# A change to a kernel

A Trainium2 kernel in Tile for eight cores. Each change is traced through the code before it is run; then its result is given, and at the end why.

## The inputs

From the reference program:

~~~python
D_MODEL = 1024
BATCH = 1
SEQ = 512
DEPTH = 1
HEAD_DIM = 64
N_HEADS_FOX = 8
N_HEADS_DIL = 8
D_FOX = N_HEADS_FOX * HEAD_DIM
D_DIL = N_HEADS_DIL * HEAD_DIM
D_MIX = D_FOX + D_DIL
D_PROJ = 3 * D_FOX + 3 * D_DIL + N_HEADS_FOX
DIL_PATTERNS = ((128, 1), (512, 4), (2048, 16))
BLOCK = 128
ROPE_THETA = 10000.0
N_GROUPS = 4
EXPERTS_PER_GROUP = 8
N_EXPERTS = N_GROUPS * EXPERTS_PER_GROUP
TOP_K_INNER = 2
D_EXPERT = 512
EPS = 1e-6
NEG = -1e30
FORGET_BIAS_INIT = 3.0
kernel_name = "hymba_fox_dilated_hmoe_block"
_drawn_inputs = setup_float32
def setup_float32(seed: int = 0) -> dict:
    key = jax.random.key(0)
    ks = jax.random.split(key, 20)
    f32 = jnp.float32
    def nrm(k, shape, scale):
        return jax.random.normal(k, shape, f32) * scale
    def gain(k, shape):
        return 1.0 + 0.02 * jax.random.normal(k, shape, f32)
    return {
        "x": jax.random.normal(ks[0], (BATCH, SEQ, D_MODEL), f32),
        "norm_mix": gain(ks[1], (DEPTH, D_MODEL)),
        "w_in": nrm(ks[2], (DEPTH, D_MODEL, D_PROJ), D_MODEL ** -0.5),
        "b_forget": FORGET_BIAS_INIT + 0.1 * jax.random.normal(ks[3], (DEPTH, N_HEADS_FOX), f32),
        "q_norm_fox": gain(ks[4], (DEPTH, HEAD_DIM)),
        "k_norm_fox": gain(ks[5], (DEPTH, HEAD_DIM)),
        "q_norm_dil": gain(ks[6], (DEPTH, HEAD_DIM)),
        "k_norm_dil": gain(ks[7], (DEPTH, HEAD_DIM)),
        "out_norm_fox": gain(ks[8], (DEPTH, D_FOX)),
        "out_norm_dil": gain(ks[9], (DEPTH, D_DIL)),
        "w_out": nrm(ks[10], (DEPTH, D_MIX, D_MODEL), D_MIX ** -0.5),
        "norm_ffn": gain(ks[11], (DEPTH, D_MODEL)),
        "w_router_group": nrm(ks[12], (DEPTH, D_MODEL, N_GROUPS), D_MODEL ** -0.5),
        "b_router_group": nrm(ks[13], (DEPTH, N_GROUPS), 0.01),
        "w_router_expert": nrm(ks[14], (DEPTH, N_GROUPS, D_MODEL, EXPERTS_PER_GROUP), D_MODEL ** -0.5),
        "b_router_expert": nrm(ks[15], (DEPTH, N_GROUPS, EXPERTS_PER_GROUP), 0.01),
        "w_gate": nrm(ks[16], (DEPTH, N_EXPERTS, D_MODEL, D_EXPERT), D_MODEL ** -0.5),
        "w_up": nrm(ks[17], (DEPTH, N_EXPERTS, D_MODEL, D_EXPERT), D_MODEL ** -0.5),
        "w_down": nrm(ks[18], (DEPTH, N_EXPERTS, D_EXPERT, D_MODEL), D_EXPERT ** -0.5),
    }
def setup_float32(seed=0):
    import zlib
    import numpy as np
    out = dict(_drawn_inputs(seed))
    spreads = {}
    factors = {'q_norm_fox': 10.724,
     'k_norm_fox': 3.373,
     'q_norm_dil': 3.165,
     'k_norm_dil': 3.597,
     'out_norm_dil': 9.021,
     'b_router_group': 29.127,
     'b_router_expert': 25.109,
     'out_norm_fox': 7.506,
     'norm_ffn': 5.72}
    for name, (base, spread) in spreads.items():
        noise = np.random.default_rng([zlib.crc32(name.encode()), seed]).standard_normal(out[name].shape)
        drawn = base * np.exp(spread * noise) if base else spread * noise
        out[name] = __import__('jax').numpy.asarray(drawn.astype(out[name].dtype))
    for name, factor in factors.items():
        out[name] = (out[name] * factor).astype(out[name].dtype)
    return out
def setup_inputs():
    return {k: jnp.asarray(v).astype(jnp.bfloat16) for k, v in setup_float32(0).items()}
~~~

## The kernel

This version passes the check below.

~~~python
import numpy as np
import ml_dtypes
import concourse.bass as bass
import concourse.tile as tile
from concourse import mybir
F32 = mybir.dt.float32
BF16 = mybir.dt.bfloat16
FP16 = mybir.dt.float16
I32 = mybir.dt.int32
ALU = mybir.AluOpType
ACTF = mybir.ActivationFunctionType
AX = mybir.AxisListType
EPS = 1e-6
CAP = 64
ENG = mybir.EngineType
GROUPS = [list(range(8))]
def input_shard_spec():
    ax = ("core_a", "core_b", "hbm")
    return {
        "w_gate": (None, ax, None, None),
        "w_up": (None, ax, None, None),
        "w_down": (None, ax, None, None),
        "b_forget": (None, ax),
    }
def _tables():
    p = np.arange(128)[:, None]
    c = np.arange(128)[None, :]
    neg = np.float32(-1e30)
    def block(delta):
        d = delta * 128 + p - c
        m = ((d >= 0) & (d <= 128)).astype(np.float64) + ((d >= 0) & (d % 4 == 0)) + ((d >= 0) & (d % 16 == 0))
        return np.where(m > 0, np.log(np.maximum(m, 1)), neg).astype(np.float32)
    bd = np.concatenate([block(3), block(2), block(1), block(0)], axis=1)
    inv_freq = (1.0 / (np.float32(10000.0) ** (np.arange(0, 64, 2, dtype=np.float32) / np.float32(64)))).astype(np.float32)
    ang = (np.arange(512, dtype=np.float32)[:, None] * inv_freq[None, :]).astype(np.float32)
    cos = np.cos(ang.astype(np.float64)).astype(np.float32)
    sin = np.sin(ang.astype(np.float64)).astype(np.float32)
    cosf = np.concatenate([cos, cos], axis=1)
    sinf = np.concatenate([-sin, sin], axis=1)
    rope = np.stack([cosf, sinf], axis=1).reshape(4, 128, 2, 64).transpose(1, 0, 2, 3).reshape(128, 512)
    ident = np.eye(128, dtype=np.float32)
    tri = (p <= c).astype(np.float32)
    pair = ((p % 64) == (c % 64)).astype(np.float32) / 1024.0
    f32 = np.concatenate([ident, pair, tri, bd], axis=1)
    iota = np.broadcast_to(np.arange(1, CAP + 1, dtype=np.float32)[None], (128, CAP))
    cmask = np.where(c <= p, 0.0, neg)
    b16 = np.concatenate([ident, (p < c).astype(np.float32), np.ones((128, 128), np.float32), iota, cmask], axis=1)
    return np.ascontiguousarray(f32), np.ascontiguousarray(rope), b16.astype(ml_dtypes.bfloat16)
def kernel(tc, ins, outs):
    nc = tc.nc
    out = outs[0]
    f32_np, rope_np, b16_np = _tables()
    f32_dram = nc.inline_tensor(f32_np, "tabf")
    rope_dram = nc.inline_tensor(rope_np, "tabr")
    b16_dram = nc.inline_tensor(b16_np, "tabb")
    def ts(o, i, s1, op0, s2=None, op1=ALU.bypass, eng=None, **kw):
        return (eng or nc.vector).tensor_scalar(out=o, in0=i, scalar1=s1, scalar2=s2, op0=op0, op1=op1, **kw)
    def tt(o, a, b, op, eng=None):
        return (eng or nc.vector).tensor_tensor(out=o, in0=a, in1=b, op=op)
    def stt(o, a, s, b, op0, op1, **kw):
        return nc.vector.scalar_tensor_tensor(out=o, in0=a, scalar=s, in1=b, op0=op0, op1=op1, **kw)
    def act(o, i, f, **kw):
        return nc.scalar.activation(out=o, in_=i, func=f, **kw)
    def zipped(*lists):
        n = max(len(x) for x in lists)
        for i in range(n):
            for x in lists:
                for f in x[i * len(x) // n:(i + 1) * len(x) // n]:
                    f()
    with (
        tc.sbuf_pool(name="const", bufs=1) as cst,
        tc.sbuf_pool(name="wts", bufs=1) as wts,
        tc.sbuf_pool(name="work", bufs=1) as wk,
        tc.psum_pool(name="ps", bufs=2) as pp,
        tc.manual_schedule(engines={ENG.PE, ENG.Activation, ENG.DVE, ENG.Pool, ENG.SP}),
    ):
        def psum(tag, dt=F32, cols=512):
            return pp.tile([128, cols], dt, tag=tag, name="ps_" + tag)
        def rsqrt(dst, src, scale, eps, n, np_=128, tag=""):
            m = wk.tile([128, n], F32, name="rs_m" + tag)[:np_]
            y = wk.tile([128, n], F32, name="rs_y" + tag)[:np_]
            a = wk.tile([128, n], F32, name="rs_a" + tag)[:np_]
            return [
                lambda: ts(m, src, scale, ALU.mult, eps, ALU.add),
                lambda: ts(y.bitcast(I32), m.bitcast(I32), -0.5, ALU.mult, float(0x5F1FFFF9), ALU.add),
                lambda: tt(a, y, y, ALU.mult),
                lambda: stt(a, a, -0.703952253, m, ALU.mult, ALU.mult),
                lambda: stt(y, a, 0.703952253 * 2.38924456, y, ALU.add, ALU.mult),
                lambda: tt(a, y, y, ALU.mult),
                lambda: stt(a, a, -0.5, m, ALU.mult, ALU.mult),
                lambda: stt(dst, a, 1.5, y, ALU.add, ALU.mult),
            ]
        pid_v = nc.vector.partition_id()
        early = tc.sbuf_pool(name="early", bufs=1)
        ep = early.__enter__()
        x_sb = ep.tile([128, 4, 1024], BF16, name="x_sb")
        xv = ins["x"][0]
        for t in range(4):
            (nc.sync if t > 1 else nc.scalar).dma_start(out=x_sb[:, t, :], in_=xv[t * 128:(t + 1) * 128, :])
        pid_s = nc.sync.partition_id()
        warm = cst.tile([128, 1], F32, name="warm")
        nc.vector.memset(warm[:], 0.0)
        lf = wk.tile([128, 8], F32, name="lf")
        nc.vector.memset(lf[:, 4:5], 0.0)
        act(warm[:], warm[:], ACTF.Exp)
        w_sb = ep.tile([128, 8, 385], BF16, name="w_sb")
        wv = ins["w_in"][0]
        for g in range(2):
            src = wv[:, g * 1536:(g + 1) * 1536].rearrange("(p k) (j h c) -> p k j h c", p=128, j=3, h=8)
            dst = w_sb[:, :, 0:384].rearrange("p k (j g c) -> p k j g c", j=3, g=2)
            for j in range(3):
                nc.sync.dma_start(out=dst[:, :, j, g, :], in_=src[:, :, j, bass.ds(pid_s, 1), :].rearrange("p k h c -> p k (h c)"))
        nc.sync.dma_start(out=w_sb[:, :, 384:385], in_=wv[:, 3072:3080].rearrange("(p k) h -> p k h", p=128)[:, :, bass.ds(pid_s, 1)])
        tabb = cst.tile([128, b16_np.shape[1]], BF16, name="tabb_sb")
        nc.gpsimd.dma_start(out=tabb[:], in_=b16_dram[:, :])
        gmix = cst.tile([128, 8], BF16, name="gmix")
        nc.gpsimd.dma_start(out=gmix[:], in_=ins["norm_mix"][0].rearrange("(p k) -> p k", p=128))
        gqk = cst.tile([128, 4, 64], BF16, name="gqk")
        for i, n in enumerate(["q_norm_fox", "q_norm_dil", "k_norm_fox", "k_norm_dil"]):
            nc.gpsimd.dma_start(out=gqk[:, i, :], in_=ins[n][0].partition_broadcast(128))
        bfor = cst.tile([128, 1], BF16, name="bfor")
        nc.gpsimd.dma_start(out=bfor[:], in_=ins["b_forget"][0].partition_broadcast(128))
        rope_t = cst.tile([128, 512], F32, name="rope_t")
        nc.sync.dma_start(out=rope_t[:], in_=rope_dram[:, :])
        tabf = cst.tile([128, f32_np.shape[1]], F32, name="tabf_sb")
        nc.sync.dma_start(out=tabf[:], in_=f32_dram[:, :])
        wo = wts.tile([128, 8, 1024], BF16, name="wo")
        wov = ins["w_out"][0]
        nc.sync.dma_start(out=wo[0:64], in_=wov[0:512, :].rearrange("(r p) d -> p r d", p=64))
        nc.sync.dma_start(out=wo[64:128], in_=wov[512:1024, :].rearrange("(r p) d -> p r d", p=64))
        xr = cst.tile([128, 512], BF16, name="xr")
        xt = xv.rearrange("(t s p) d -> s t p d", t=4, s=8)
        for hf in range(2):
            for t in range(4):
                nc.sync.dma_start(
                    out=xr[hf * 64 + t * 16:hf * 64 + (t + 1) * 16, :],
                    in_=xt[bass.ds(pid_s, 1), t, :, hf * 512:(hf + 1) * 512].rearrange("s p d -> (s p) d"),
                )
        ones_f = cst.tile([128, 128], F32, name="ones_f")
        nc.gpsimd.memset(ones_f[:], 1.0)
        ident_h = cst.tile([128, 128], FP16, name="ident_h")
        nc.gpsimd.tensor_copy(ident_h[:], tabb[:, 0:128])
        gqk_f = cst.tile([128, 4, 64], F32, name="gqk_f")
        ts(gqk_f[:, 0:2, :], gqk[:, 0:2, :], 0.125, ALU.mult, eng=nc.gpsimd)
        nc.gpsimd.tensor_copy(gqk_f[:, 2:4, :], gqk[:, 2:4, :])
        bfor_f = cst.tile([128, 1], F32, name="bfor_f")
        nc.gpsimd.tensor_copy(bfor_f[:], bfor[:])
        gout = cst.tile([128, 8], BF16, name="gout")
        nc.gpsimd.dma_start(out=gout[0:64, :], in_=ins["out_norm_fox"][0].rearrange("(r p) -> p r", p=64))
        nc.gpsimd.dma_start(out=gout[64:128, :], in_=ins["out_norm_dil"][0].rearrange("(r p) -> p r", p=64))
        gffn = cst.tile([128, 512], BF16, name="gffn")
        for hf in range(2):
            nc.gpsimd.dma_start(out=gffn[hf * 64:(hf + 1) * 64, :], in_=ins["norm_ffn"][0][hf * 512:(hf + 1) * 512].partition_broadcast(64))
        gfr = cst.tile([128, 8], BF16, name="gfr")
        nc.gpsimd.dma_start(out=gfr[:].rearrange("p (q b) -> p q b", q=4), in_=ins["norm_ffn"][0].rearrange("(q p b) -> p q b", q=4, p=128))
        wr = cst.tile([128, 5, 4, 16], BF16, name="wr")
        nc.gpsimd.dma_start(out=wr[:, 4, :, 0:8], in_=ins["w_router_group"][0].rearrange("(q p b) g -> p q (b g)", q=4, p=128))
        for g in range(4):
            nc.gpsimd.dma_start(out=wr[:, g], in_=ins["w_router_expert"][0][g].rearrange("(q p b) e -> p q (b e)", q=4, p=128))
        br = cst.tile([64, 36], BF16, name="br")
        nc.gpsimd.dma_start(out=br[:, 0:4], in_=ins["b_router_group"][0].partition_broadcast(64))
        nc.gpsimd.dma_start(out=br[:, 4:36], in_=ins["b_router_expert"][0].rearrange("g e -> (g e)").partition_broadcast(64))
        wg, wu, wd = [], [], []
        LOADS = []
        for e in range(4):
            g_ = wts.tile([128, 8, 512], BF16, name=f"wg{e}")
            u_ = wts.tile([128, 8, 512], BF16, name=f"wu{e}")
            d_ = wts.tile([128, 4, 1024], BF16, name=f"wd{e}")
            LOADS.append((g_, ins["w_gate"][0][e]))
            LOADS.append((u_, ins["w_up"][0][e]))
            LOADS.append((d_, ins["w_down"][0][e]))
            wg.append(g_)
            wu.append(u_)
            wd.append(d_)
        def load_weights(lo, hi, hold=False):
            for i in range(lo, hi):
                w_, src = LOADS[i]
                if hold and i == lo:
                    nc.vector.memset(w_[0:1, 0, 0:1], 0.0)
                nc.sync.dma_start(out=w_[:], in_=src.rearrange("(k p) f -> p k f", p=128))
        load_weights(0, 5)
        ident = tabf[:, 0:128]
        pair_f = tabf[:, 128:256]
        tri_f = tabf[:, 256:384]
        bias_d = tabf[:, 384:896]
        rope = rope_t[:].rearrange("p (t s c) -> p t s c", t=4, s=2)
        ident_b = tabb[:, 0:128]
        tri_b = tabb[:, 128:256]
        ones_b = tabb[:, 256:384]
        iota_b = tabb[:, 384:384 + CAP]
        cmask_b = tabb[:, 384 + CAP:512 + CAP]
        gout_f = cst.tile([128, 8], F32, name="gout_f")
        nc.gpsimd.tensor_copy(gout_f[:], gout[:])
        gfr_f = cst.tile([128, 8], F32, name="gfr_f")
        nc.gpsimd.tensor_copy(gfr_f[:], gfr[:])
        wr_f = cst.tile([128, 8, 36], F32, name="wr_f")
        wrv = wr_f[:].rearrange("p (q b) z -> p q b z", q=4)
        gfv = gfr_f[:].rearrange("p (q b) -> p q b", q=4).unsqueeze(3)
        tt(wrv[:, :, :, 0:4], wr[:, 4, :, 0:8].rearrange("p q (b g) -> p q b g", b=2), gfv.to_broadcast([128, 4, 2, 4]), ALU.mult, nc.gpsimd)
        for g in range(4):
            tt(wrv[:, :, :, 4 + g * 8:12 + g * 8], wr[:, g].rearrange("p q (b e) -> p q b e", b=2), gfv.to_broadcast([128, 4, 2, 8]), ALU.mult, nc.gpsimd)
        br_f = cst.tile([64, 36], F32, name="br_f")
        nc.gpsimd.tensor_copy(br_f[:], br[:])
        ssx = wk.tile([128, 4], F32, name="ssx")
        junk = wk.tile([128, 1024], BF16, name="junk")
        junk2 = wk.tile([128, 1024], BF16, name="junk2")
        gmix_f = cst.tile([128, 8], F32, name="gmix_f")
        def ssx_dve(t):
            nc.vector.tensor_tensor_reduce(out=junk2[:], in0=x_sb[:, t, :], in1=x_sb[:, t, :], scale=1.0, scalar=0.0, op0=ALU.mult, op1=ALU.add, accum_out=ssx[:, t:t + 1])
        ssx_dve(0)
        nc.vector.tensor_copy(gmix_f[:], gmix[:])
        ssx_dve(2)
        rx = wk.tile([128, 4], F32, name="rx")
        epsx = wk.tile([128, 4], F32, name="epsx")
        xh = ep.tile([128, 8, 512], BF16, name="xh")
        xl = ep.tile([128, 8, 512], BF16, name="xl")
        xs = x_sb[:].rearrange("p t (c k) -> p t k c", k=8)
        XT = []
        for k2 in range(4):
            pt = psum("ac"[k2 % 2], BF16, 1024)
            XT.append(pt)
        for t in range(4):
            for k in range(8):
                nc.tensor.transpose(XT[k // 2][:, k % 2 * 512 + t * 128:k % 2 * 512 + (t + 1) * 128], xs[:, t, k, :], ident_b)
        for k in (0, 2, 4, 6, 1, 3, 5, 7):
            src = XT[k // 2][:, k % 2 * 512:(k % 2 + 1) * 512]
            act(xh[:, k, :], src, ACTF.Copy, scale=gmix_f[:, k:k + 1])
            stt(xl[:, k, :], src, gmix_f[:, k:k + 1], xh[:, k, :], ALU.mult, ALU.subtract)
        for t in (1, 3):
            act(junk[:], x_sb[:, t, :], ACTF.Square, accum_out=ssx[:, t:t + 1])
        ts(epsx[:], ssx[:], EPS / 1024, ALU.mult, EPS * EPS, ALU.add)
        vv = wk.tile([128, 4, 2, 64], F32, name="vv")
        fz = wk.tile([128, 4], F32, name="fz")
        F = ep.tile([128, 4, 4, 64], F32, name="F")
        H = ep.tile([128, 4, 640], FP16, name="H")
        T = ep.tile([128, 4, 5, 128], FP16, name="T")
        ssq = wk.tile([128, 4, 4], F32, name="ssq")
        rqk = wk.tile([128, 4, 4], F32, name="rqk")
        o_sb = wk.tile([128, 4, 130], F32, name="o_sb")
        ncum = ep.tile([128, 512], F32, name="ncum")
        PS, QN, AT = {}, {}, {}
        def project(t):
            ps = PS[t] = psum("bd"[t % 2])
            for k in (0, 2, 4, 6, 1, 3, 5, 7):
                nc.tensor.matmul(ps[:, 0:385], lhsT=xh[:, k, t * 128:(t + 1) * 128], rhs=w_sb[:, k, :], start=(k == 0), stop=False)
                nc.tensor.matmul(ps[:, 0:385], lhsT=xl[:, k, t * 128:(t + 1) * 128], rhs=w_sb[:, k, :], start=False, stop=(k == 7))
        def squares(t):
            QN[t] = ep.tile([128, 4, 64], F32, name=f"qn{t}", tag="qn", bufs=2)
            act(QN[t][:].rearrange("p j c -> p (j c)"), PS[t][:, 0:256], ACTF.Square)
        def evac(t):
            act(fz[:, t:t + 1], PS[t][:, 384:385], ACTF.Copy, scale=rx[:, t:t + 1])
            act(vv[:, t], PS[t][:, 256:384], ACTF.Copy, scale=rx[:, t:t + 1])
        def chain(t):
            return [
                lambda: nc.vector.tensor_reduce(out=ssq[:, t, :], in_=QN[t][:], axis=AX.X, op=ALU.add),
            ] + rsqrt(rqk[:, t, :], ssq[:, t, :], 1.0 / 64, epsx[:, t:t + 1], 4, tag=f"q{t}")
        def views(t):
            f = F[:, t]
            fd = f.rearrange("p (a b) c -> p a b c", b=2)[:, :, 1, :]
            h_ = H[:, t]
            qhi = h_[:, 0:384].rearrange("p (a b) -> p a b", b=192)[:, :, 0:64]
            khi = h_[:, 256:512].rearrange("p (a d c) -> p a d c", a=2, d=2)
            return f, fd, h_, qhi, khi
        def big(t):
            f, fd, h_, qhi, khi = views(t)
            t1 = ep.tile([128, 2, 64], F32, name=f"t1{t}", tag="t1", bufs=2)
            t2 = ep.tile([128, 2, 64], F32, name=f"t2{t}", tag="t2", bufs=2)
            def rot(hf):
                o = slice(hf * 32, hf * 32 + 32)
                s = slice(32 - hf * 32, 64 - hf * 32)
                tt(t2[:, :, o], fd[:, :, s], rope[:, t, 1, o].unsqueeze(1).to_broadcast([128, 2, 32]), ALU.mult)
            return [
            ] + [
                lambda j=j: stt(f[:, j, :], PS[t][:, j * 64:(j + 1) * 64], rqk[:, t, j:j + 1], gqk_f[:, j, :], ALU.mult, ALU.mult) for j in (1, 3, 0, 2)
            ] + [
                lambda: rot(0),
                lambda: rot(1),
                lambda: tt(t1[:], fd, rope[:, t, 0, :].unsqueeze(1).to_broadcast([128, 2, 64]), ALU.mult),
                lambda: tt(fd, t1[:], t2[:], ALU.add),
                lambda: (k_hi(t), nc.vector.tensor_copy(qhi, f[:, 0:2, :])),
                lambda: tt(h_[:, 64:192].rearrange("p (a c) -> p a c", a=2), f[:, 0:2, :], qhi, ALU.subtract),
                lambda: tt(h_[:, 512:640].rearrange("p (a c) -> p a c", a=2), f[:, 2:4, :], khi[:, :, 0, :], ALU.subtract),
            ]
        def k_hi(t):
            f, fd, h_, qhi, khi = views(t)
            nc.scalar.copy(khi, f[:, 2:4, :].unsqueeze(2).to_broadcast([128, 2, 2, 64]))
        def flip(t, copy):
            pt = psum("a", FP16, 1024)
            for j in range(5):
                nc.tensor.transpose(pt[:, j * 128:(j + 1) * 128], H[:, t, j * 128:(j + 1) * 128], ident_h[:])
            copy(T[:, t].rearrange("p j c -> p (j c)"), pt[:, 0:640])
        def score(t, g):
            n = (t + 1) * 128
            ps = psum("b")
            psv = ps[:, 0:n].rearrange("p (t c) -> p t c", c=128)
            rows = slice(g * 64, g * 64 + 64)
            nc.tensor.matmul(psv, lhsT=T[:, t, g, :], rhs=T[:, 0:t + 1, 2 + g, :], start=True, stop=False)
            nc.tensor.matmul(psv, lhsT=T[rows, t, g, :], rhs=T[rows, 0:t + 1, 4, :], start=False, stop=(g == 1))
            if g == 0:
                nc.tensor.matmul(ps[:, n - 128:n], lhsT=ident_b, rhs=cmask_b, start=False, stop=True)
            AT[t, g] = [ps]
        def lowest(t, g):
            n = (t + 1) * 128
            ps = AT[t, g][0]
            bias = bias_d[:, 512 - n:512] if g else ncum[:, 0:n]
            s = ep.tile([128, 512], F32, name=f"s{g}{t}", tag="s", bufs=3)
            mn = wk.tile([128, 1], F32, name=f"mn{g}{t}")
            nc.vector.tensor_tensor_reduce(out=s[:, 0:n], in0=ps[:, 0:n], in1=bias, scale=-1.0, scalar=3e38, op0=ALU.add, op1=ALU.min, accum_out=mn[:])
            AT[t, g] += [s, mn]
        def expo(t, g):
            n = (t + 1) * 128
            _, s, mn = AT[t, g]
            l = wk.tile([128, 1], F32, name=f"l{g}{t}")
            act(s[:, 0:n], s[:, 0:n], ACTF.Exp, scale=-1.0, bias=mn[:], accum_out=l[:])
            AT[t, g] += [l]
        def flip_p(t, g, copy):
            n = (t + 1) * 128
            s = AT[t, g][1]
            pt = psum("c")
            for k in range(t + 1):
                nc.tensor.transpose(pt[:, k * 128:(k + 1) * 128], s[:, k * 128:(k + 1) * 128], ident)
            pT = ep.tile([128, 512], F32, name=f"pT{g}{t}", tag="pT", bufs=2)
            copy(pT[:, 0:n], pt[:, 0:n])
            AT[t, g] += [pT]
        def pv(t, g):
            pT = AT[t, g][4]
            po = psum("d")
            for k in range(t + 1):
                nc.tensor.matmul(po[:, 0:64], lhsT=pT[:, k * 128:(k + 1) * 128], rhs=vv[:, k, g, :], start=(k == 0), stop=(k == t))
            AT[t, g] += [po]
        def out_o(t, g):
            l, po = AT[t, g][3], AT[t, g][5]
            o_ = o_sb[:, t, g * 64:(g + 1) * 64]
            rl = wk.tile([128, 1], F32, name=f"rl{g}{t}")
            nc.vector.reciprocal(rl[:], l[:])
            ts(o_, po[:, 0:64], rl[:], ALU.mult)
            nc.vector.tensor_tensor_reduce(out=junk2[:, 0:64], in0=o_, in1=o_, scale=1.0, scalar=0.0, op0=ALU.mult, op1=ALU.add, accum_out=o_sb[:, t, 128 + g:129 + g])
        def stir(n):
            pj = psum("c")
            for i in range(n):
                nc.tensor.matmul(pj[:], lhsT=ident_b, rhs=tabb[:, 0:512], start=True, stop=True)
        z = wk.tile([128, 4], F32, name="z")
        az = wk.tile([128, 4], F32, name="az")
        def gate_in():
            ts(z[:], fz[:], bfor_f[:], ALU.add)
            stt(az[:], z[:], -1.0, z[:], ALU.mult, ALU.max)
        def gate_log():
            act(az[:], az[:], ACTF.Exp, scale=-1.0)
            act(az[:], az[:], ACTF.Ln, bias=1.0)
        def gate_out():
            def add(t):
                tt(lf[:, 5 + t:6 + t], lf[:, 4 + t:5 + t], lf[:, t:t + 1], ALU.add)
            return [lambda: stt(lf[:, 0:4], z[:], 0.0, az[:], ALU.min, ALU.subtract), lambda: add(0), lambda: add(1), lambda: add(2)]
        def cumulate():
            pc = psum("a")
            for t in range(4):
                c_ = pc[:, t * 128:(t + 1) * 128]
                nc.tensor.matmul(c_, lhsT=lf[:, t:t + 1].to_broadcast([128, 128]), rhs=tri_f, start=True, stop=(t == 0))
                if t:
                    nc.tensor.matmul(c_, lhsT=lf[:, 4 + t:5 + t].to_broadcast([128, 128]), rhs=ones_f[:], start=False, stop=True)
            act(ncum[:], pc[:], ACTF.Copy, scale=-1.0)
        V, S = nc.vector.tensor_copy, nc.scalar.copy
        project(0)
        squares(0)
        zipped(rsqrt(rx[:], ssx[:], 1.0 / 1024, EPS, 4, tag="x"), chain(0))
        evac(0)
        project(1)
        squares(1)
        evac(1)
        zipped(big(0), chain(1))
        project(2)
        squares(2)
        flip(0, S)
        evac(2)
        zipped(big(1), chain(2))
        project(3)
        score(0, 1)
        squares(3)
        evac(3)
        gate_in()
        flip(1, S)
        lowest(0, 1)
        expo(0, 1)
        gate_log()
        score(1, 1)
        stir(2)
        flip_p(0, 1, S)
        pv(0, 1)
        stir(6)
        nop = [lambda: None]
        zipped(big(2), chain(3), nop * 5 + [lambda: lowest(1, 1)], nop * 12 + gate_out())
        act(warm[:], az[:, 0:1], ACTF.Exp)
        cumulate()
        flip(2, S)
        for f in big(3):
            f()
        expo(1, 1)
        score(2, 1)
        flip_p(1, 1, S)
        pv(1, 1)
        flip(3, V)
        lowest(2, 1)
        expo(2, 1)
        score(3, 1)
        out_o(0, 1)
        lowest(3, 1)
        flip_p(2, 1, S)
        expo(3, 1)
        out_o(1, 1)
        seq = [(2, 1), (3, 1), (3, 0), (2, 0), (1, 0), (0, 0)]
        for i in range(1, len(seq) + 1):
            if i + 1 < len(seq):
                score(*seq[i + 1])
                lowest(*seq[i + 1])
            pv(*seq[i - 1])
            if i < len(seq):
                flip_p(*seq[i], V if i in (1, 3, 5) else S)
            if i + 1 < len(seq):
                expo(*seq[i + 1])
            out_o(*seq[i - 1])
        early.__exit__(None, None, None)
        late = tc.sbuf_pool(name="late", bufs=1, reuse_waits="tile")
        lp = late.__enter__()
        ob = lp.tile([64, 8, 130], F32, name="ob")
        with tc.collective(replica_groups=GROUPS, shared_outs=[ob[:]], sems=1, stream="o") as cc:
            (recv,) = cc.sems
            inc = cc.remote_dma_broadcast_einops(
                ob[:], o_sb[:], remote_sem=recv, rearrange="R (S p) t f -> S (t p) R f", sizes={"S": 8, "p": 16})
            cc.wait_inc(recv, inc, acquire=[ob[:]])
        pw = [psum("b"), psum("d")]
        for c in range(2):
            for hf in range(2):
                nc.tensor.matmul(pw[c][hf * 64:(hf + 1) * 64, 0:256], lhsT=ident_b[:, hf * 64:(hf + 1) * 64], rhs=xr[:, c * 256:(c + 1) * 256], start=True, stop=False, skip_group_check=True)
        stir(14)
        sso = wk.tile([64, 2], F32, name="sso")
        nc.vector.tensor_reduce(out=sso[:], in_=ob[:, :, 128:130].rearrange("p r g -> p g r"), axis=AX.X, op=ALU.add)
        load_weights(5, 8, hold=True)
        rso = wk.tile([64, 2], F32, name="rso")
        for f in rsqrt(rso[:], sso[:], 1.0 / 512, EPS, 2, 64, tag="o"):
            f()
        oT = lp.tile([128, 8, 64], F32, name="oT")
        o_hi = lp.tile([128, 8, 64], FP16, name="o_hi")
        o_lo = lp.tile([128, 8, 64], FP16, name="o_lo")
        for q in range(2):
            r_ = slice(q * 4, q * 4 + 4)
            ts(ob[:, r_, 0:64], ob[:, r_, 0:64], rso[:, 0:1], ALU.mult)
            act(ob[:, r_, 64:128], ob[:, r_, 64:128], ACTF.Copy, scale=rso[:, 1:2])
        PO = []
        for q in range(2):
            pt = psum("a")
            PO.append(pt)
            for r in range(4):
                nc.tensor.transpose(pt[:, r * 64:(r + 1) * 64], ob[:, q * 4 + r, 0:128], ident[0:64, 0:64])
        for q in range(2):
            r_ = slice(q * 4, q * 4 + 4)
            tt(oT[:, r_], PO[q][:, 0:256].rearrange("p (r c) -> p r c", r=4), gout_f[:, r_].unsqueeze(2).to_broadcast([128, 4, 64]), ALU.mult)
            S(o_hi[:, r_], oT[:, r_])
            tt(o_lo[:, r_], oT[:, r_], o_hi[:, r_], ALU.subtract)
        h = wk.tile([128, 512], F32, name="h")
        ssh = wk.tile([128, 2], F32, name="ssh")
        mine = lp.tile([128, 512], BF16, name="mine")
        hT = wk.tile([128, 4, 128], F32, name="hTr")
        for c in range(2):
            for r0 in (0, 4):
                for src in (o_hi, o_lo):
                    for r in range(r0, r0 + 4):
                        for hf in range(2):
                            nc.tensor.matmul(pw[c][hf * 64:(hf + 1) * 64, 0:256], lhsT=src[:, r, :], rhs=wo[:, r, hf * 512 + c * 256:hf * 512 + (c + 1) * 256], start=False, stop=(r == 7 and src is o_lo), skip_group_check=True)
        pm = psum("a")
        PT = []
        for c in range(2):
            cs = slice(c * 256, (c + 1) * 256)
            S(h[:, cs], pw[c][:, 0:256])
            nc.vector.tensor_tensor_reduce(out=junk2[:, 0:256], in0=h[:, cs], in1=h[:, cs], scale=1.0, scalar=0.0, op0=ALU.mult, op1=ALU.add, accum_out=ssh[:, c:c + 1])
            tt(mine[:, cs], h[:, cs], gffn[:, cs], ALU.mult)
            pt = psum("c")
            hv = h[:, cs].rearrange("p (c b) -> p b c", b=2)
            for b in range(2):
                nc.tensor.transpose(pt[:, b * 128:(b + 1) * 128], hv[:, b, :], ident)
            PT.append(pt)
        for c in range(2):
            nc.tensor.matmul(pm[:, 0:1], lhsT=pair_f, rhs=ssh[:, c:c + 1], start=(c == 0), stop=(c == 1))
            S(hT[:, 2 * c:2 * c + 2].rearrange("p b c -> p (b c)"), PT[c][:, 0:256])
        pz = psum("d")
        for i in range(8):
            c, b, hf = i // 4, i // 2 % 2, i % 2
            nc.tensor.matmul(pz[0:64, 0:36], lhsT=hT[:, 2 * c + b, hf * 64:(hf + 1) * 64], rhs=wr_f[:, hf * 4 + c * 2 + b, :], start=(i == 0), stop=(i == 7))
        rh = wk.tile([128, 1], F32, name="rh")
        for f in rsqrt(rh[:], pm[:, 0:1], 1.0, EPS, 1, tag="h"):
            f()
        zr = wk.tile([64, 36], F32, name="zr")
        stt(zr[:], pz[0:64, 0:36], rh[0:64], br_f[:], ALU.mult, ALU.add)
        al = lp.tile([128, 8, 512], BF16, name="al")
        gall = lp.tile([128, 4, 33], F32, name="gall")
        comb = lp.tile([64, 33], F32, name="comb")
        nc.scalar.copy(comb[:, 32:33], rh[0:64])
        with tc.collective(replica_groups=GROUPS, shared_outs=[al[:], gall[:]], sems=2, stream="h") as cc:
            recv_h, recv_g = cc.sems
            inc_h = cc.remote_dma_broadcast_einops(
                al[:], mine[:], remote_sem=recv_h, repeat="R (q p) f -> S (R p) q f", sizes={"q": 8, "p": 16})
            mg = wk.tile([64, 1], F32, name="mg")
            nc.vector.tensor_reduce(out=mg[:], in_=zr[:, 0:4], axis=AX.X, op=ALU.max, negate=True)
            eg = wk.tile([64, 4], F32, name="eg")
            sg = wk.tile([64, 1], F32, name="sg")
            act(eg[:], zr[:, 0:4], ACTF.Exp, bias=mg[:], accum_out=sg[:])
            ng = wk.tile([64, 4], F32, name="ng")
            ts(ng[:], zr[:, 0:4], mg[:], ALU.add, 0.0, ALU.is_lt)
            zm = wk.tile([64, 4, 8], F32, name="zm")
            stt(zm[:], ng[:].unsqueeze(2).to_broadcast([64, 4, 8]), -1e30, zr[:, 4:36].rearrange("p (g e) -> p g e", g=4), ALU.mult, ALU.add)
            zmf = zm[:].rearrange("p g e -> p (g e)")
            top = wk.tile([64, 8], F32, name="top")
            nc.vector.max(top[:], zmf)
            dv = wk.tile([64, 1], F32, name="dv")
            tt(dv[:], top[:, 1:2], top[:, 0:1], ALU.subtract)
            e2 = wk.tile([64, 1], F32, name="e2")
            act(e2[:], dv[:], ACTF.Exp)
            act(warm[0:64], e2[:], ACTF.Silu)
            den = wk.tile([64, 1], F32, name="den")
            c1 = wk.tile([64, 32], F32, name="c1")
            ts(c1[:], zmf, top[:, 0:1], ALU.is_equal)
            c2 = wk.tile([64, 32], F32, name="c2")
            ts(c2[:], zmf, top[:, 1:2], ALU.is_equal)
            stt(den[:], e2[:], 1.0, sg[:], ALU.add, ALU.mult)
            g1 = wk.tile([64, 1], F32, name="g1")
            nc.vector.reciprocal(g1[:], den[:])
            stt(c1[:], c2[:], e2[:], c1[:], ALU.mult, ALU.add)
            ts(comb[:, 0:32], c1[:], g1[:], ALU.mult)
            inc_g = cc.remote_dma_broadcast_einops(
                gall[:], comb[:], remote_sem=recv_g, repeat="R (t p) f -> S (R p) t f", sizes={"t": 4, "p": 16})
            cc.wait_inc(recv_g, inc_g, acquire=[gall[:]])
            cc.wait_inc(recv_h, inc_h, acquire=[al[:]])
        stir(13)
        ga = wk.tile([128, 4, 4], F32, name="ga")
        nc.vector.tensor_copy(ga[:], gall[:, :, bass.ds(pid_v * 4, 4)])
        load_weights(8, 12, hold=True)
        m4 = wk.tile([128, 4, 4], BF16, name="m4")
        ts(m4[:], ga[:], 0.0, ALU.is_gt)
        pc = psum("a")
        m4f = m4[:].rearrange("p t e -> p (t e)")
        nc.tensor.matmul(pc[:, 0:16], lhsT=tri_b, rhs=m4f, start=True, stop=False, skip_group_check=True)
        for t in range(4):
            nc.tensor.matmul(pc[:, 4 * t + 4:20].rearrange("p (t e) -> p t e", e=4), lhsT=ones_b, rhs=m4[:, t, :].unsqueeze(1).to_broadcast([128, 4 - t, 4]), start=False, stop=(t == 3), skip_group_check=True)
        pos = wk.tile([128, 16], F32, name="pos")
        stt(pos[:], pc[:, 0:16], 1.0, m4f, ALU.add, ALU.mult)
        most = wk.tile([128, 1], F32, name="most")
        most_i = wk.tile([128, 1], I32, name="most_i")
        sel = lp.tile([128, 4, 4, CAP], BF16, name="sel")
        selg = lp.tile([128, 4, 4, CAP], BF16, name="selg")
        selr = lp.tile([128, 4, 4, CAP], BF16, name="selr")
        xg = lp.tile([128, 8, 4 * CAP], BF16, name="xg")
        def dispatch(extra=lambda: None):
            for t in range(4):
                tt(sel[:, t], iota_b.unsqueeze(1).to_broadcast([128, 4, CAP]), pos[:, t * 4:(t + 1) * 4].unsqueeze(2).to_broadcast([128, 4, CAP]), ALU.is_equal)
                act(selr[:, t].rearrange("p e c -> p (e c)"), sel[:, t].rearrange("p e c -> p (e c)"), ACTF.Copy, scale=gall[:, t, 32:33])
            extra()
            PG = [psum(t_) for t_ in "bdbd"]
            for t in range(4):
                for d in range(8):
                    ps = PG[d // 2]
                    nc.tensor.matmul(ps[:, d % 2 * 256:(d % 2 + 1) * 256], lhsT=al[:, d // 4 * 4 + t, d % 4 * 128:(d % 4 + 1) * 128], rhs=selr[:, t].rearrange("p e c -> p (e c)"), start=(t == 0 and d % 2 == 0), stop=(t == 3), skip_group_check=True)
            for d2 in range(4):
                (V if d2 % 2 else S)(xg[:, d2 * 2:d2 * 2 + 2, :], PG[d2][:].rearrange("p (d c) -> p d c", d=2))
            for t in range(4):
                tt(selg[:, t], sel[:, t], ga[:, t, :].unsqueeze(2).to_broadcast([128, 4, CAP]), ALU.mult)
        def count():
            nc.vector.tensor_reduce(out=most[:], in_=pc[:, 16:20], axis=AX.X, op=ALU.max)
            nc.vector.tensor_copy(most_i[:], most[:])
        y_sb = lp.tile([128, 2, 1024], BF16, name="y_sb", tag="ob")
        hx = lp.tile([128, 4, 4, CAP], BF16, name="hx")
        selT = lp.tile([128, 2, 512], BF16, name="selT")
        def gate_up(e):
            pgu = psum("a")
            pgv = pgu[:].rearrange("p (u f c) -> p u f c", u=2, f=4)
            for u, w_ in enumerate((wg[e], wu[e])):
                for f in range(4):
                    for k in range(8):
                        nc.tensor.matmul(pgv[:, u, f, :], lhsT=w_[:, k, f * 128:(f + 1) * 128], rhs=xg[:, k, e * CAP:(e + 1) * CAP], start=(k == 0), stop=(k == 7))
            sl = lp.tile([128, 256], F32, name=f"sl{e}", tag="sl", bufs=2)
            act(sl[:], pgu[:, 0:256], ACTF.Silu)
            tt(hx[:, e].rearrange("p f c -> p (f c)"), sl[:], pgu[:, 256:512], ALU.mult)
        def down(pr):
            for j in range(2):
                py = psum("cd"[j])
                pyv = py[:].rearrange("p (h f) -> p h f", h=2)
                for f in range(4):
                    for ei in range(2):
                        e = pr * 2 + ei
                        wdv = wd[e][:, f, :].rearrange("p (h j c) -> p h j c", h=2, j=2)[:, :, j, :]
                        nc.tensor.matmul(pyv[ei * 64:(ei + 1) * 64], lhsT=hx[:, e, f, :], rhs=wdv, start=(f == 0), stop=(f == 3))
                (V if j else S)(y_sb[:, pr, j * 512:(j + 1) * 512], py[:])
        def turn():
            pt = psum("c", BF16, 1024)
            for pr in range(2):
                for t in range(4):
                    nc.tensor.transpose(pt[:, pr * 512 + t * 128:pr * 512 + (t + 1) * 128], selg[:, t, 2 * pr:2 * pr + 2, :].rearrange("p e c -> p (e c)"), ident_b)
            V(selT[:].rearrange("p r c -> p (r c)"), pt[:])
        yt_all = wts.tile([128, 2, 8, 256], BF16, name="yt_all", tag="wo")
        yt = [yt_all[:, j] for j in range(2)]
        def scatter(j, add=False):
            ytv = yt[j].rearrange("p (h t) f -> p h t f", h=2)
            for t in range(4):
                ps = psum("ab"[t % 2])
                psv = ps[:].rearrange("p (h f) -> p h f", h=2)
                for pr in range(2):
                    nc.tensor.matmul(ps[:], lhsT=selT[:, pr, t * 128:(t + 1) * 128], rhs=y_sb[:, pr, j * 512:(j + 1) * 512], start=(pr == 0), stop=(pr == 1))
                if add:
                    tt(ytv[:, :, t, :], psv, ytv[:, :, t, :], ALU.add)
                else:
                    (V if t % 2 else S)(ytv[:, :, t, :], psv)
        dispatch(count)
        n_most = nc.values_load(most_i[0:1, 0:1], min_val=0, max_val=512)
        gate_up(0)
        gate_up(1)
        turn()
        gate_up(2)
        gate_up(3)
        down(0)
        down(1)
        scatter(0)
        scatter(1)
        with tc.If(n_most > CAP, preferred_fallthrough_block=False):
            with tc.For_i(CAP, n_most, CAP):
                ts(pos[:], pos[:], -float(CAP), ALU.add)
                dispatch()
                for e in range(4):
                    gate_up(e)
                turn()
                for pr in range(2):
                    down(pr)
                for j in range(2):
                    scatter(j, True)
        yr = [lp.tile([128, 8, 256], BF16, name=f"yr{j}") for j in range(2)]
        fa = [wts.tile([128, 8, 256], BF16, name=f"fa{j}", tag=f"wg{j}") for j in range(2)]
        fin = [wk.tile([128, 256], BF16, name=f"fin{j}") for j in range(2)]
        def combine(j):
            pf = psum("c")
            for r in range(8):
                nc.tensor.matmul(pf[:, 0:256], lhsT=ident_b, rhs=yr[j][:, r, :], start=(r == 0), stop=(r == 7))
            tt(fin[j][:], pf[:, 0:256], h[:, j * 256:(j + 1) * 256], ALU.add)
        with tc.collective(replica_groups=GROUPS, shared_outs=[yr[0][:], yr[1][:], fa[0][:], fa[1][:]], sems=4, stream="y") as cc:
            def send_y(j):
                return cc.remote_dma_broadcast_einops(yr[j][:], yt[j], remote_sem=cc.sems[j], rearrange="R (S p) q f -> S (q p) R f", sizes={"S": 8, "p": 16})
            def send_f(j):
                return cc.remote_dma_broadcast_einops(fa[j][:], fin[j][:], remote_sem=cc.sems[2 + j], repeat="R (q p) f -> S (R p) q f", sizes={"q": 8, "p": 16})
            y0 = send_y(0)
            y1 = send_y(1)
            stir(4)
            cc.wait_inc(cc.sems[0], y0, acquire=[yr[0][:]])
            combine(0)
            f0 = send_f(0)
            cc.wait_inc(cc.sems[1], y1, acquire=[yr[1][:]])
            combine(1)
            f1 = send_f(1)
            cc.wait_inc(cc.sems[2], f0, acquire=[fa[0][:]])
            cc.wait_inc(cc.sems[3], f1, acquire=[fa[1][:]])
        for j in range(2):
            for hf in range(2):
                (nc.sync if hf else nc.scalar).dma_start(
                    out=out[0].rearrange("(t p) (h j f) -> p h t j f", p=128, h=2, j=2)[:, hf, :, j, :],
                    in_=fa[j][:].rearrange("p (h t) f -> p h t f", h=2)[:, hf])
        late.__exit__(None, None, None)
~~~

## The check

Each version is built for the chip and then run in the instruction-level simulator with its race detector on. The run must end, and the outputs must be finite and agree with the reference within bounds. A version can fail by a data race, a semaphore race, a deadlock, NaN or inf, wrong values, a read of memory that it has not written, or a refusal by the build. The simulator fills memory that was never written with NaN and refuses most reads of bytes that still belong to an earlier tile. Tile gives a tile its slot at its first write; tiles of one tag take their slots in the order in which the code first writes them, while other ready work may be reordered; a deadlock over slots is found when the kernel is built. The race detector takes semaphore waits and drains, with what follows from them, as order. Queue order serves between TensorE's matmuls and transposes, except in the row-tile case below; on another engine it does not order a compute instruction's write after an earlier compute instruction's read, whatever the distance. It also counts as data races, when nothing orders them, two engines on one PSUM bank and 32-partition quadrant, reads included; two matmuls from different row tiles of one tiling mode into one bank and quadrant; and two Pool instructions in which different Q7 cores both read or both write the same 16 partitions, the cores being counted from each operand's start partition. A wait on an engine's compute instruction covers its earlier compute instructions. Most reads of SBUF or PSUM bytes last written under another tensor's name are refused, padding included.

## Change 1, to the kernel above

~~~diff
--- before.py
+++ after.py
@@ -616,19 +616,6 @@
         gate_up(3)
         down(0)
         down(1)
-        scatter(0)
-        scatter(1)
-        with tc.If(n_most > CAP, preferred_fallthrough_block=False):
-            with tc.For_i(CAP, n_most, CAP):
-                ts(pos[:], pos[:], -float(CAP), ALU.add)
-                dispatch()
-                for e in range(4):
-                    gate_up(e)
-                turn()
-                for pr in range(2):
-                    down(pr)
-                for j in range(2):
-                    scatter(j, True)
         yr = [lp.tile([128, 8, 256], BF16, name=f"yr{j}") for j in range(2)]
         fa = [wts.tile([128, 8, 256], BF16, name=f"fa{j}", tag=f"wg{j}") for j in range(2)]
         fin = [wk.tile([128, 256], BF16, name=f"fin{j}") for j in range(2)]
@@ -642,17 +629,38 @@
                 return cc.remote_dma_broadcast_einops(yr[j][:], yt[j], remote_sem=cc.sems[j], rearrange="R (S p) q f -> S (q p) R f", sizes={"S": 8, "p": 16})
             def send_f(j):
                 return cc.remote_dma_broadcast_einops(fa[j][:], fin[j][:], remote_sem=cc.sems[2 + j], repeat="R (q p) f -> S (R p) q f", sizes={"q": 8, "p": 16})
-            y0 = send_y(0)
-            y1 = send_y(1)
-            stir(4)
-            cc.wait_inc(cc.sems[0], y0, acquire=[yr[0][:]])
-            combine(0)
-            f0 = send_f(0)
-            cc.wait_inc(cc.sems[1], y1, acquire=[yr[1][:]])
-            combine(1)
-            f1 = send_f(1)
-            cc.wait_inc(cc.sems[2], f0, acquire=[fa[0][:]])
-            cc.wait_inc(cc.sems[3], f1, acquire=[fa[1][:]])
+            def finish(more):
+                scatter(0)
+                if more:
+                    scatter(1)
+                    with tc.For_i(CAP, n_most, CAP):
+                        ts(pos[:], pos[:], -float(CAP), ALU.add)
+                        dispatch()
+                        for e in range(4):
+                            gate_up(e)
+                        turn()
+                        for pr in range(2):
+                            down(pr)
+                        for j in range(2):
+                            scatter(j, True)
+                y0 = send_y(0)
+                if not more:
+                    scatter(1)
+                y1 = send_y(1)
+                if not more:
+                    stir(4)
+                cc.wait_inc(cc.sems[0], y0, acquire=[yr[0][:]])
+                combine(0)
+                f0 = send_f(0)
+                cc.wait_inc(cc.sems[1], y1, acquire=[yr[1][:]])
+                combine(1)
+                f1 = send_f(1)
+                cc.wait_inc(cc.sems[2], f0, acquire=[fa[0][:]])
+                cc.wait_inc(cc.sems[3], f1, acquire=[fa[1][:]])
+            with tc.If(n_most > CAP, preferred_fallthrough_block=False) as some:
+                finish(True)
+            with some.Else():
+                finish(False)
         for j in range(2):
             for hf in range(2):
                 (nc.sync if hf else nc.scalar).dma_start(
~~~

### Trace

1. Diff hunks, in order.
 - Hunk 1 removes `scatter(0)`, `scatter(1)` and the `tc.If`/`tc.For_i` overflow loop from before the allocation of `yr`, `fa`, `fin`. This touches `yt_all` (tag "wo"), PSUM tags a, b, c, d, and reads of `wg[e]`, `wu[e]`, `wd[e]`.
 - Hunk 2 adds `finish(more)` inside `with tc.collective(... stream="y")`. It holds the scatters, the loop, the sends, waits and combines on `cc.sems[0..3]`.
 - Hunk 2 also calls it twice, under `tc.If(n_most > CAP)` and under `some.Else()`. No shape or index inside the moved helpers changes.

2. Data flow when the branch is not taken. `scatter(0)` writes `yt[0]` for t=0..3 over both halves; `send_y(0)` reads it; `scatter(1)` writes `yt[1]`; `send_y(1)` reads it. Does the send of j=0 read anything that `scatter(1)` writes? `yt[j] = yt_all[:, j]`, so the two halves are disjoint columns: 0..2047 and 2048..4095 elements. No conflict.

3. Data flow when the branch is taken. `scatter(0)` and `scatter(1)` write without adding, then the loop subtracts 64 from `pos` per trip. With n_most=130 the starts are 64 and 128, so two trips cover positions 65..128 and 129..192. Each trip ends with `scatter(j, True)`, which adds into `yt`. `send_y(0)` follows the loop, so it carries the final sum. The first write precedes the add on the path, and arithmetic is unchanged.

4. Cores may disagree about the branch, because `n_most` comes from each core's own `ga`. Can a core then wait for an increment that nobody sends? Both branches contain one `send_y(0)`, one `send_y(1)`, one `send_f(0)` and one `send_f(1)`, on the same four `cc.sems`. Each core therefore sends every message exactly once, and each wait on `y0`, `y1`, `f0`, `f1` has its eight senders. The lines themselves balance, provided both branches are given the same increments; how the collective counts two textual sends is not printed.

5. PSUM rotation inside the branches. `scatter` takes "a","b","a","b"; `combine` takes "c"; `stir` takes "c"; the loop's `dispatch` takes b, d, b, d and `gate_up` takes "a". Each tag has `bufs=2` and each tile is evacuated in the same helper (`stir`'s tile is never read). Within `dispatch`, four live tiles are two of b and two of d, which fits. The `pc` tile in tag "a" is last read by `pos` and `count`, before the branch. Closed.

6. Tile `yt_all` has tag "wo" with one slot. The earlier tile `wo` is last read by the `pw` matmuls, long before. Its first write is now inside a branch, and `send_y` in that branch reads it under the same name. Each path writes it before reading. Closed as to data.

7. Tiles `yr[j]` are fresh names in `lp`, so they follow no earlier tile of their own tag. A peer's write to `yr` during the local loop touches no loop operand: the loop uses `sel`, `selr`, `selg`, `xg`, `hx`, `selT`, `y_sb`, `al`, `gall` and others, but not `yr`. Closed.

8. Tiles `fa[j]` differ: `fa = [wts.tile([128, 8, 256], BF16, name=f"fa{j}", tag=f"wg{j}") ...]`, in pool `wts` with `bufs=1`. So `fa[0]` takes the slot of `wg0`, and `fa[1]` that of `wg1`. Who reads `wg0` last? In the old code it was `gate_up(0)` in the overflow loop, which stood before the collective that names `fa` in `shared_outs`. Release of `wg0` and `wg1` could finish before the collective opened.

9. In the new code the order of text is: `tc.collective(... shared_outs=[yr[0][:], yr[1][:], fa[0][:], fa[1][:]])` opens; then, inside, `tc.If`; inside that, the loop with `for e in range(4): gate_up(e)`, where `lhsT=w_[:, k, f * 128:(f + 1) * 128]` reads `wg[0]` and `wg[1]`. Hence the last readers of the old tenants now lie inside the collective that gives out the new tenants of the same slots.

10. Is memory really overwritten early by peers? A peer issues `send_f(0)` only after `cc.wait_inc(cc.sems[0], y0, ...)` and `combine(0)`, and that needs the slow core's `send_y(0)`, which stands after its loop. Causally the bytes of `wg0` are finished with before any `fa[0]` data arrives; `fa[1]` is the same through `sems[1]`. So in pure data terms the overlay would be safe, and a silent overwrite is not the likely form.

11. Does slot allocation see that? A slot passes on when the old tile is released, and the release depends on all accessors of the old tile, the loop's `gate_up` included. The collective must hold the addresses in `shared_outs` before peers may be told that they are ready. If that claim is made at the opening, `fa[0]` asks for the slot of `wg0`, whose release waits for `gate_up(0)` in the `If`, which is inside and after the opening. With every engine under `tc.manual_schedule`, order cannot be turned round. That is a cycle: opening → release of `wg0` → loop → opening.

12. If the claim is instead made at the first send or `acquire=[fa[0][:]]`, does the cycle vanish? That write lies in the same `If` block as the loop. An `If` is scheduled as one discrete unit. `wg0` is a tile from outside with an accessor in the `If` arm; a release that must serve both arms belongs after the loop on one path and must also hold on the `Else` path, where `finish(False)` writes `fa` and never reads `wg0`. A release placed past the whole `If` would again be waited for from inside it. Only a release placed separately in each arm would escape. The code that decides this is not printed.

13. Other places. `load_weights` wrote all of `wg0..3` before `gate_up`; no load into these slots follows. `fin[j]` is a fresh work tile, written by `combine` on either path. `h` is older. The final DMAs read `fa[j]` after the `If`; both arms acquire it. `scatter(1)` now stands beside `send_y(0)`: the DMA reads `yt[0]` while DVE and ScalarE write `yt[1]`, disjoint by step 2. The Trainium skill says that a DMA's data has landed only when its semaphore has the full count; the waits still precede each `combine`.

14. Weighing. Arithmetic, semaphore balance and data order hold on both paths. The fault found is the overlay: `fa0`/`fa1` are shared outputs of a collective that now encloses the last reads of `wg0`/`wg1` in the same single slots. The likely first consequence is a slot wait that can never be met, found at build time. A refusal of conditional sends inside one collective is the second possibility, and a pass needs lazy claiming with a release in each arm. The forecast is a deadlock over the `wg0`/`wg1` slots.

Verdict before the run: it deadlocks (chance of passing: 24 in 100).

### Result

The version deadlocked.

~~~text
concourse.bass_interp.DeadlockException: Deadlock detected!
Tile fa0_1369 (needed by I-1374, InstRemoteDMABroadcastHostgenTriggerAnt from kernel.py::627) is waiting for a slot of tag 'wg0' of pool 'wts' (bufs=1); all of that tag's slots are held by wg0_186.
Tile fa1_1370 (needed by I-1374, InstRemoteDMABroadcastHostgenTriggerAnt from kernel.py::627) is waiting for a slot of tag 'wg1' of pool 'wts' (bufs=1); all of that tag's slots are held by wg1_189.
If the tiles on a line above must be live at the same time, raise bufs= for their tag or give some of them another tag.
Core 0, ins I-1375, InstRegisterAlu from kernel.py::627 deadlocked waiting for instruction I-1374, InstRemoteDMABroadcastHostgenTriggerAnt from kernel.py::627 to start in instruction I-1375
Core 0, ins I-1376, BassTileConditionalBlock from kernel.py::660 deadlocked waiting for instruction I-1374, InstRemoteDMABroadcastHostgenTriggerAnt from kernel.py::627 to complete in instruction I-1376
Core 0, ins I-1376, BassTileConditionalBlock from kernel.py::660 deadlocked waiting for instruction I-1375, InstRegisterAlu from kernel.py::627 to start in instruction I-1376
Core 0, ins I-1921, InstDMACopy from kernel.py::666 deadlocked waiting for instruction I-1919, InstRemoteWaitInc from kernel.py::658 to complete in instruction I-1921
Core 0, ins I-1921, InstDMACopy from kernel.py::666 deadlocked waiting for instruction I-1854, InstRemoteWaitInc from kernel.py::658 to complete in instruction I-1921
Core 0, ins I-1921, InstDMACopy from kernel.py::666 deadlocked waiting for instruction I-1376, BassTileConditionalBlock from kernel.py::660 to start in instruction I-1921
Core 0, ins I-1922, InstDMACopy from kernel.py::666 deadlocked waiting for instruction I-1376, BassTileConditionalBlock from kernel.py::660 to start in instruction I-1922
Core 0, ins I-1923, Ins
~~~

## Trying a fix

Step 11 found it: `fa0_1369` and `fa1_1370`, needed by the opening trigger I-1374, wait for `wg0_186` and `wg1_189`, and conditional block I-1376 waits for I-1374. The repair must supply slots free before the opening; fresh `lp` tiles, like `yr`, do so.

~~~diff
--- before.py
+++ after.py
@@ -618,5 +618,5 @@
         down(1)
         yr = [lp.tile([128, 8, 256], BF16, name=f"yr{j}") for j in range(2)]
-        fa = [wts.tile([128, 8, 256], BF16, name=f"fa{j}", tag=f"wg{j}") for j in range(2)]
+        fa = [lp.tile([128, 8, 256], BF16, name=f"fa{j}") for j in range(2)]
         fin = [wk.tile([128, 256], BF16, name=f"fin{j}") for j in range(2)]
         def combine(j):
~~~

With fresh slots the opening no longer waits for `gate_up` inside the conditional block. Two tiles of 4 KiB raise the `late` pool from about 42 to 50 KiB per partition, below the roughly 60 KiB of the closed `early` pool whose space it reuses. The remaining risk is a fault hidden so far: sends on one semaphore from both arms, or `yt_all` and `fin` being first written inside an arm. Both arms send equal counts, so a pass is more likely. Chance of passing: 72 in 100.

The patched version passed the check.

The run confirms that fresh `lp` slots end the cycle, and that equal sends in both arms and the first writes of `yt_all` and `fin` there pass the check; which arm each core took is not printed, and the patched version was not run on a chip. The patch cures the fault and keeps the whole change. It gives up only the reuse of the `wg0` and `wg1` space, 8 KiB per partition.

## Why change 1 failed

The rule comes from the message: a tile waits until the old tenant of its slot is released, and the trigger that opens a collective claims every tile in `shared_outs`. A conditional block inside that holds the collective's sends and waits, as here, cannot start its work before that claim is met. Before the change the `tc.If` with its loop stood ahead of the collective, so the last reads of the weights needed nothing from the opening.

On a chip. The build stops while the instructions are being ordered, so no program exists and nothing reaches a chip.

The trace in hindsight. The forecast was right. Steps 9 and 11 decided it, and both hold.

Step 11 rested on an "If", and step 12 on where a release is placed, which is not printed. The message settles it: the claim is at the opening, so step 12's other case does not arise. Step 14's second possibility, a refusal of conditional sends, is not borne out: the patched version keeps both arms with their sends and passes.

To carry over. When work moves inside a collective, check whether it holds the last reads or writes of tiles whose slots the collective's `shared_outs` reuse: the opening claims those slots, and here the whole `If` block inside waits for that claim to complete.
